# A change to a kernel

A Trainium2 kernel in raw Bass. Each change is traced through the code before it is run; then its result is given, and at the end why.

## The inputs

From the reference program:

~~~python
D_MODEL = 1024
BATCH = 1
SEQ = 256
DEPTH = 4
DEC_BATCH = 8
DEC_SEQ = 4
PAST_LEN = 2048
PAGE_SIZE = 128
N_MIXERS = 3
N_RWKV = (DEPTH + 2) // 3
N_GDN = (DEPTH + 1) // 3
N_HGRN = DEPTH // 3
N_VRES = N_RWKV - 1
RWKV_N = 64
RWKV_H = D_MODEL // RWKV_N
DECAY_LORA = 64
AAA_LORA = 64
MV_LORA = 32
GATE_LORA = 128
RWKV_LNX_EPS = 64e-5
GDN_H = 8
GDN_DK = 128
GDN_DV = 128
GDN_CONV = 4
GDN_CHUNK = 64
GDN_QK = GDN_H * GDN_DK
GDN_VD = GDN_H * GDN_DV
GDN_CONV_DIM = 2 * GDN_QK + GDN_VD
GDN_IN = GDN_CONV_DIM + GDN_VD + 2 * GDN_H
HGRN_DK = 128
HGRN_H = D_MODEL // HGRN_DK
HGRN_DV = D_MODEL // HGRN_H
HGRN_CHUNK = 32
HGRN_FK = HGRN_H * HGRN_DK
HGRN_VD = HGRN_H * HGRN_DV
HGRN_IN = 2 * HGRN_FK + 2 * HGRN_VD
D_FF = 2816
FFN_CONV = 3
NORM_EPS = 1e-6
L2_EPS = 1e-6
kernel_name = 'hybrid_rwkv7_gdn_hgrn2_convffn_step'
~~~

The reference program's inputs, by name, type and shape:

~~~text
x_prompt: float32 [1, 256, 1024]
x_sample: float32 [8, 4, 1024]
state_rwkv_shift: float32 [2, 8, 1024]
state_rwkv_wkv: float32 [2, 8, 16, 64, 64]
state_gdn_conv: float32 [1, 8, 3, 3072]
state_gdn_S: float32 [1, 8, 8, 128, 128]
state_hgrn_S: float32 [1, 8, 8, 128, 128]
state_ffn_conv: float32 [4, 8, 2, 5632]
norm_mix_pre: float32 [4, 1024]
norm_mix_post: float32 [4, 1024]
norm_ffn_pre: float32 [4, 1024]
norm_ffn_post: float32 [4, 1024]
rwkv_mix: float32 [2, 6, 1024]
rwkv_w_rkv: float32 [2, 3, 1024, 1024]
rwkv_w0: float32 [2, 1024]
rwkv_w1: float32 [2, 1024, 64]
rwkv_w2: float32 [2, 64, 1024]
rwkv_a0: float32 [2, 1024]
rwkv_a1: float32 [2, 1024, 64]
rwkv_a2: float32 [2, 64, 1024]
rwkv_v0: float32 [1, 1024]
rwkv_v1: float32 [1, 1024, 32]
rwkv_v2: float32 [1, 32, 1024]
rwkv_g1: float32 [2, 1024, 128]
rwkv_g2: float32 [2, 128, 1024]
rwkv_k_k: float32 [2, 1024]
rwkv_k_a: float32 [2, 1024]
rwkv_r_k: float32 [2, 16, 64]
rwkv_lnx_w: float32 [2, 1024]
rwkv_lnx_b: float32 [2, 1024]
rwkv_w_o: float32 [2, 1024, 1024]
gdn_w_in: float32 [1, 1024, 4112]
gdn_conv_w: float32 [1, 4, 3072]
gdn_a_log: float32 [1, 8]
gdn_dt_bias: float32 [1, 8]
gdn_norm_w: float32 [1, 128]
gdn_w_o: float32 [1, 1024, 1024]
hgrn_w_in: float32 [1, 1024, 4096]
hgrn_lb: float32 [4, 1024]
hgrn_norm_w: float32 [1, 128]
hgrn_w_o: float32 [1, 1024, 1024]
ffn_w_up: float32 [4, 1024, 5632]
ffn_conv_w: float32 [4, 3, 5632]
ffn_w_down: float32 [4, 2816, 1024]
~~~

## The kernel

This version passes the check below. Parts that the changes do not touch are left out, as marked.

~~~python
from contextlib import ExitStack
import concourse.bass as bass
from concourse import mybir
F32 = mybir.dt.float32
F32R = mybir.dt.float32r
U32 = mybir.dt.uint32
ALU = mybir.AluOpType
ACT = mybir.ActivationFunctionType
AX_X = mybir.AxisListType.X
P = 128
D = 1024
KC = D // P
NPR = 256
NB = 8
NT = 4
NS = NB * NT
T = NPR + NS
# ... lines 18 to 28 left out
RW_DECAY = 0.6065306597126334
# ... lines 30 to 66 left out
def build(nc, A, OUT):
    ctx = ExitStack()
    with ctx:
# ... lines 70 to 72 left out
        def sem(name):
            if name not in sems:
                sems[name] = ctx.enter_context(nc.semaphore(name))
            return sems[name]
# ... lines 77 to 80 left out
        arena = sb("arena", [P, 12 * SLOT])
# ... lines 82 to 98 left out
        ones = sb("ones", [P, P])
# ... lines 100 to 106 left out
        seg = sb("seg", [P, T])
# ... lines 108 to 125 left out
        cen = sb("cen", [P, 4, KC, 2])
        els = sb("els", [P, KC, NB])
# ... lines 128 to 135 left out
        bk = [bank[0][:, :], bank[1][:, :]] + [wide[i // 2][:, (i % 2) * 512:(i % 2 + 1) * 512] for i in range(6)]
# ... lines 137 to 141 left out
        X, H, SQ = act3("X"), act3("H"), act3("SQ")
        S = [act3(f"A{i}") for i in range(9)]
        MX = flat("H", 2)[:, 0:4096].rearrange("p (g m q t) -> p g m q t", g=2, m=4, q=4)
        T2 = flat("A0")[:, 0:2048].rearrange("p (g m q t) -> p g m q t", g=2, m=4, q=2)
        ARp = flat("A6", 2)[:, 0:4096].rearrange("p (c b q t) -> p c b q t", c=KC, b=2, q=2)
        ARs = flat("A6", 2)[:, 4096:4608].rearrange("p (c q t) -> p c q t", c=KC, q=2)
        filled = {"scalar": sem("filled_for_scalar"), "vector": sem("filled_for_vector")}
        drained = {"scalar": sem("drained_by_scalar"), "vector": sem("drained_by_vector")}
        landed = [sem(f"weights_landed{i}") for i in range(RING)]
        slab_used = sem("slab_used")
        told = {}
        seen = {}
        def signal(name):
            told[name] = told.get(name, 0) + 1
            return sem(name)
        def after(eng, name, n=1):
            seen[id(eng), name] = seen.get((id(eng), name), 0) + n
            return seen[id(eng), name]
        def after_dma(eng, name, n=1):
            return after(eng, name, 16 * n)
        mark = {}
# ... lines 163 to 167 left out
        def freed(b):
            if b not in holder:
                return sem("basics_ready"), 1
            e, k = holder[b]
            return drained[e], k + 1
        def result(e, *banks):
            k = n_filled[e]
            n_filled[e] += 1
            (act_bank if e == "scalar" else vec_bank).append(banks[0])
            for b in banks:
                holder[b] = (e, k)
            return k
# ... lines 180 to 249 left out
        def span(lead):
            return lead + NPR + NB * (lead + NT)
        def buf(n, lead):
            return flat("A5", 2)[:, n * span(lead):(n + 1) * span(lead)]
        def split(ap, lead):
            return ap[:, lead:lead + NPR], ap[:, lead + NPR:lead + NPR + NB * (lead + NT)].rearrange(
                "p (b t) -> p b t", b=NB)[:, :, lead:lead + NT]
# ... lines 257 to 262 left out
        def _(pe):
# ... lines 264 to 278 left out
            def linear_slab(w, rhs, tiles, key, ready=None, k_rows=P, nk=KC, m=P):
                for q in range(tiles):
                    b = lin_bank()
                    pe.wait_ge(*freed(b))
                    for k in range(nk):
                        if ready and q == 0:
                            pe.wait_ge(sem(ready), after(pe, ready))
                        mm = nc.tensor.matmul(bk[b][0:m, 0:T], w(k, q), rhs(k), start=(k == 0), stop=(k == nk - 1))
                    mm.then_inc(filled["scalar"], 1)
# ... lines 288 to 294 stand in the diff
                        b = lin_bank()
                        pe.wait_ge(*freed(b))
                        for k in range(KC):
                            if s == 0 and q == 0:
                                pe.wait_ge(sem(ready), after(pe, ready))
                            cols_ = slice(q * P, (q + 1) * P)
                            mm = three(bk[b][:, 0:T], wh[:, k, cols_], wl[:, k, cols_],
                                       act3r(x_hi)[:, k, :], act3r(x_lo)[:, k, :], k == 0, k == KC - 1)
# ... lines 303 to 308 stand in the diff
                state["slab"] += 1
                pe.wait_ge(sem("hi_ready"), after(pe, "hi_ready"))
# ... lines 311 to 313 left out
                        for w in (w_hi[:, hi_slot(n), :], w_lo[:, n % RING, :])]
            def three(out, wh, wl, xh, xl, first, last):
# ... lines 316 to 329 stand in the diff
                    b = 4 + c % 2
                    pe.wait_ge(*freed(b))
                    mm = nc.tensor.matmul(bk[b][:, 0:T], weights[:, :], src[:, c, :], start=True, stop=True)
                    mm.then_inc(filled[consumer], 1)
                    result(consumer, b)
            def turn(dst, src, n, base=0):
                return nc.tensor.transpose(dst, src, ident[base:base + n, base:base + n])
# ... lines 337 to 345 left out
            def conv_state_out(rows):
                pe.wait_ge(sem("last_saved"), after(pe, "last_saved"))
                for q in range(3):
                    b = 6 + q % 2
                    pe.wait_ge(*freed(b))
                    for i in range(3):
                        mm = turn(bk[b][0:rows, i * P:(i + 1) * P], last[:, 3 * q + i, 0:rows], P)
# ... lines 353 to 359 stand in the diff
                        wh, wl = split_slab()
                        for q in range(2):
                            b = lin_bank()
                            pe.wait_ge(*freed(b))
                            for k in range(KC):
# ... lines 365 to 367 left out
                                mm = three(bk[b][:, 0:T], wh[:, k, cols_], wl[:, k, cols_],
                                           act3r("A4")[:, k, :], act3r("H")[:, k, :], k == 0, k == KC - 1)
# ... lines 370 to 372 left out
                for m in range(4):
# ... lines 374 to 377 left out
                    for s in range(3):
# ... lines 379 to 388 left out
                                    done = result("scalar", bs[q])
                            kt += 1
# ... lines 391 to 398 stand in the diff
                    for g in range(2):
                        yb, pb = lvl_banks(g)
# ... lines 401 to 428 left out
                for _ in between:
                    pass
# ... lines 431 to 437 stand in the diff
                square_linear(4, "A6", "A4", ("v", j), "mix_split")
                if j:
# ... lines 440 to 450 left out
                square_linear(4, "A5", "A2", ("k", j), "mix_split")
                mark["mix_used", j, 1] = mark[("k", j), 7]
                square_linear(4, "A6", "A1", ("r", j), "mix_split")
# ... lines 454 to 461 left out
                for c in range(KC):
                    linear_slab(lambda k, q: sl2[0:64, c * P:(c + 1) * P], lambda k: lora[0:64, :], 1, ("w2", j, c), nk=1)
# ... lines 464 to 480 left out
                pe.wait_ge(sem("shift_saved"), after(pe, "shift_saved"))
# ... lines 482 to 489 left out
                for r in range(4):
# ... lines 491 to 516 left out
                    for b in range(2):
# ... lines 518 to 544 left out
                        for g in range(2):
# ... lines 546 to 550 left out
                            if b:
                                nc.tensor.matmul(bk[bb][:, 0:P], sp[:, g, :], ARp[:, c, b, 1, :],
# ... lines 553 to 575 left out
                for c in range(KC):
# ... lines 577 to 579 left out
                    pe.wait_ge(*freed(b))
                    mm = nc.tensor.matmul(bk[b][:, 0:T], bones[:, :], S[5][:, c, :], start=True, stop=True)
# ... lines 582 to 589 stand in the diff
                pe.wait_ge(sem("sample_state_in"), after_dma(pe, "sample_state_in", 2))
                pe.wait_ge(*freed(0))
# ... lines 592 to 596 left out
                for q, src in enumerate((V_, K_, B_)):
                    mm = turn(bk[1][0:NS, q * P:(q + 1) * P], src[:, c, NPR:T], P)
# ... lines 599 to 601 left out
                for hh in range(2):
                    rows = slice(64 * hh, 64 * hh + 64)
                    rhs = ARs[rows, c].rearrange("p q t -> p (q t)")
# ... lines 605 to 635 left out
                for hh in range(2):
# ... lines 637 to 640 left out
                    for b in range(NB):
                        mm = nc.tensor.matmul(o[:, b * NT:(b + 1) * NT], sst[:, 0, b * 64:(b + 1) * 64],
                                              rms_[:, hh, b * NT:(b + 1) * NT], start=False, stop=(b == NB - 1))
# ... lines 644 to 656 left out
                for q in range(2):
                    pe.wait_ge(*freed(1 - q))
                    for i in range(4):
                        b = 4 * q + i
                        mm = turn(bk[1 - q][0:64, i * P:(i + 1) * P], sst[:, 1, b * 64:(b + 1) * 64], P)
# ... lines 662 to 668 stand in the diff
                linear_slab(lambda k, q: w[:, k, 0:8], lambda k: H[:, k, :], 1, "gbeta", m=8)
                i = linear_slab(lambda k, q: w[:, k, 8:16], lambda k: H[:, k, :], 1, "gdecay", m=8)
                free_after(filled["scalar"], i + 1)
                conv_state_out(72)
                tile_stats(ones, "square_ready")
                tile_stats(ones, "square_ready")
# ... lines 675 to 682 left out
                for h in range(8):
                    b = 4 + h % 2
                    pe.wait_ge(*freed(b))
                    mm = nc.tensor.matmul(bk[b][:, 0:T], ident[0:8, h:h + 1].to_broadcast([8, P]), g8[:, 2, :], start=True, stop=True)
# ... lines 687 to 689 left out
                Q, K, V, QG = S[1], S[4], S[2], S[7]
                for r in range(2):
                    kt, ks, masked = {}, [0, 0], [0, 0]
                    for g in range(2):
                        for hh in range(2):
                            h = 4 * r + 2 * g + hh
                            pe.wait_ge(*freed(hh))
                            for q, (src, b) in enumerate(((V, 0), (K, 0), (V, 1), (K, 1))):
                                mm = turn(bk[hh][:, q * P:(q + 1) * P], src[:, h, b * P:(b + 1) * P], P)
# ... lines 699 to 758 left out
                            mm.then_inc(filled["vector"], 1)
                            ks[g] = mark["gstate", r, b, g] = result("vector", bb)
# ... lines 761 to 768 stand in the diff
                for q, src in enumerate((V, K)):
                    mm = turn(bk[0][0:NS, q * P:(q + 1) * P], src[:, h, NPR:T], P)
# ... lines 771 to 800 left out
                for b in range(NB):
                    mm = nc.tensor.matmul(bk[0][:, b * NT:(b + 1) * NT], sraw[:, b * P:(b + 1) * P],
                                          QG[:, h, NPR + b * NT:NPR + (b + 1) * NT], start=False, stop=(b == NB - 1))
# ... lines 804 to 808 left out
                    nc.tensor.matmul(bk[1 - q], tms[:, 1, :], vms[:, q, :], start=True, stop=True).then_inc(filled["vector"], 1)
                    mark["sraw", "gdn", h] = result("vector", 1 - q)
# ... lines 811 to 817 stand in the diff
                    pe.wait_ge(sem("level_operands"), after(pe, "level_operands"))
                    q_, k_ = (Q, K) if l == 0 else (QL, KL)
# ... lines 820 to 836 left out
                AT = flat("A1")[:, 0:2048].rearrange("p (h b t) -> p h b t", h=8, b=2)
                ATS = flat("A1")[0:NS, 2048:2304].rearrange("p (h t) -> p h t", h=8)
                for h in range(8):
                    g = h % 2
                    pe.wait_ge(*freed(g))
                    for q, (src, b) in enumerate(((V, 0), (KD, 0), (V, 1), (KD, 1))):
                        mm = turn(bk[g][:, q * P:(q + 1) * P], src[:, h, b * P:(b + 1) * P], P)
# ... lines 844 to 846 left out
                    for q, src in enumerate((V, KD)):
                        mm = turn(bk[2 + g][0:NS, q * P:(q + 1) * P], src[:, h, NPR:T], P)
# ... lines 849 to 917 left out
        def _(act):
# ... lines 919 to 922 left out
            def fn(out, in_, f, bias=0.0, scale=1.0):
                if f == ACT.Copy and not isinstance(bias, float):
                    f = ACT.Identity
                return nc.scalar.activation(out, in_, f, bias=bias, scale=scale)
            def squares(src, hear_name=None):
                for c in range(KC):
                    if hear_name:
                        act.wait_ge(sem(hear_name), after(act, hear_name))
                    fn(SQ[:, c, :], src[:, c, :], ACT.Square).then_inc(signal("square_ready"), 1)
            def rms():
                act.wait_ge(filled["scalar"], take())
                fn(rstd[:, :], bk4(n_taken["n"]), ACT.Ln, bias=eps[:, 0:1], scale=1.0 / D).then_inc(drained["scalar"], 1)
                act.wait_ge(drained["scalar"], n_taken["n"])
                fn(rstd[:, :], rstd[:, :], ACT.Exp, scale=-0.5).then_inc(signal("rstd_ready"), 1)
                act.wait_ge(sem("rstd_ready"), told["rstd_ready"])
# ... lines 938 to 972 left out
            def head_rstd(dst, scale, e):
# ... lines 974 to 977 left out
                fn(dst, dst, ACT.Exp, scale=-0.5).then_inc(signal("rk_ready"), 1)
# ... lines 979 to 999 left out
            def ffn(i):
# ... lines 1001 to 1003 left out
                for c in range(KC):
                    act.wait_ge(sem("h_to_split"), after(act, "h_to_split"))
                    fn(act3r("A4")[:, c, :], H[:, c, :], ACT.Copy).then_inc(signal("x_hi"), 1)
                lead = FW - 1
                def gate(p):
                    for q in range(2):
                        act.wait_ge(sem("gate_conv"), after(act, "gate_conv"))
                        cv = buf(4 + (p % 2) * 4 + 2 + q, lead)[:, 0:NPR + NB * (lead + NT)]
# ... lines 1012 to 1037 left out
                for s in range(2, 12):
                    split_hi(n0 + 2 * FPAIR + s)
                    if s % 3 == 1:
# ... lines 1041 to 1048 stand in the diff
                fn(sout[0:72, 0:P], psb()[0:72, 0:P], ACT.Copy).then_inc(drained["scalar"], 1)
                act.wait_ge(drained["scalar"], n_taken["n"])
                o = sem("sample_state_out")
# ... lines 1052 to 1064 left out
            def rwkv(j):
# ... lines 1066 to 1074 left out
                if j:
# ... lines 1076 to 1078 left out
                    for c in range(KC):
                        evac(SQ[:, c, :], ACT.Sigmoid, pcol("v0", 0, c))
# ... lines 1081 to 1096 left out
                squares(S[0], "kk_raw")
                head_rstd(S[1], 1.0, 0)
# ... lines 1099 to 1108 stand in the diff
                for r in range(4):
                    for g in range(2):
# ... lines 1111 to 1157 left out
                for c in range(KC):
                    act.wait_ge(drained["vector"], mark["mean", j, c] + 1)
                    fn(SQ[:, c, :], S[5][:, c, :], ACT.Square).then_inc(signal("square_ready"), 1)
# ... lines 1161 to 1164 left out
            def gdn():
# ... lines 1166 to 1201 left out
                fn(g8[:, 2, :], g8[:, 2, :], ACT.Exp, scale=-1.0).then_inc(signal("scalar_chain"), 1)
# ... lines 1203 to 1215 left out
                fn(neg[0:NS, 2, :], tb[0:NS, 2, 8:16], ACT.Exp).then_inc(signal("scalar_chain"), 1)
# ... lines 1217 to 1223 left out
                fn(S[3], S[6], ACT.Exp).then_inc(signal("eg_ready"), 1)
                act.wait_ge(sem("eg_ready"), told["eg_ready"])
                hear_conv_out()
                for r in range(2):
# ... lines 1228 to 1232 left out
                    for g in range(2):
                        act.wait_ge(sem("exponents_ready"), after(act, "exponents_ready"))
                        fn(ysb[:, g, :], ysb[:, g, :], ACT.Exp).then_inc(signal("decays_exp"), 1)
                        act.wait_ge(sem("decays_exp"), told["decays_exp"])
                    for g in range(2):
                        for hh in range(2):
                            h = 4 * r + 2 * g + hh
                            act.wait_ge(sem("sample_exponents"), after(act, "sample_exponents"))
                            fn(ms[:, 1, 0, :], ms[:, 1, 0, :], ACT.Exp).then_inc(signal("sample_decays"), 1)
# ... lines 1242 to 1281 left out
            def hgrn():
# ... lines 1283 to 1294 left out
                fn(S[5], S[3], ACT.Exp).then_inc(signal("exp_cumulated"), 1)
                act.wait_ge(sem("exp_cumulated"), told["exp_cumulated"])
                act.wait_ge(sem("to_end_ready"), after(act, "to_end_ready"))
                fn(S[6], S[6], ACT.Exp).then_inc(signal("exp_to_end"), 1)
                act.wait_ge(sem("exp_to_end"), told["exp_to_end"])
                for l in range(1, LEVELS + 1):
# ... lines 1301 to 1304 left out
                    fn(e, e, ACT.Exp, scale=-1.0).then_inc(signal("distance_exp"), 1)
# ... lines 1306 to 1332 left out
            def rows_in(n, r0, src):
                act.dma_start(stage[r0:r0 + src.shape[0], n * P:(n + 1) * P], src).then_inc(sem("params_landed"), 16)
# ... lines 1335 to 1362 left out
            fn(gpar[:, 2:3], gpar[:, 0:1], ACT.Exp).then_inc(signal("scalar_chain"), 1)
# ... lines 1364 to 1367 left out
            fn(lb[:, 0:4, :], lb[:, 0:4, :], ACT.Exp).then_inc(signal("lb_exp"), 1)
# ... lines 1369 to 1410 left out
        def _(dve):
            V = nc.vector
# ... lines 1413 to 1421 left out
            def tt(out, a, b, op=ALU.mult):
                return V.tensor_tensor(out, a, b, op)
            def ts(out, a, s1, s2=None, o0=ALU.mult, o1=None):
                if s2 is None:
                    return V.tensor_scalar(out, a, s1, None, o0)
                return V.tensor_scalar(out, a, s1, s2, o0, o1)
# ... lines 1428 to 1439 left out
            def split_tiles(make, full, hi, lo, name):
                for step in range(KC + 2):
                    if step < KC:
                        make(step).then_inc(signal("tile_made"), 1)
                    if 1 <= step <= KC:
                        dve.wait_ge(sem("tile_made"), after(dve, "tile_made"))
                        V.tensor_copy(act3r(hi)[:, step - 1, :], full[:, step - 1, :]).then_inc(signal("tile_hi"), 1)
                    if step >= 2:
                        dve.wait_ge(sem("tile_hi"), after(dve, "tile_hi"))
                        tt(act3r(lo)[:, step - 2, :], full[:, step - 2, :], act3r(hi)[:, step - 2, :],
                           ALU.subtract).then_inc(signal(name), 1)
            def split_lo(n):
                dve.wait_ge(sem("hi_ready"), after(dve, "hi_ready"))
                raw = ring[:, n % RING, 0:slab_size(n)]
                tt(w_lo[:, n % RING, 0:slab_size(n)], raw, w_hi[:, hi_slot(n), 0:slab_size(n)],
                   ALU.subtract).then_inc(signal("lo_ready"), 1)
            def post_norm(kind, i, out=S[3], scratch=SQ):
                dve.wait_ge(sem("rstd_ready"), after(dve, "rstd_ready"))
                for c in range(KC):
                    stt(scratch[:, c, :], out[:, c, :], pcol(kind, i, c), rstd[:, :]).then_inc(signal("vector_chain"), 1)
                    dve.wait_ge(sem("vector_chain"), told["vector_chain"])
                    tt(X[:, c, :], X[:, c, :], scratch[:, c, :], ALU.add).then_inc(signal("x_ready"), 1)
                dve.wait_ge(sem("x_ready"), told["x_ready"])
            def conv(n_in, n_out, width, coef, name):
# ... lines 1464 to 1466 left out
                ts(o[:, 0:n], e[:, 0:n], coef(0)).then_inc(signal("vector_chain"), 1)
                dve.wait_ge(sem("vector_chain"), told["vector_chain"])
# ... lines 1469 to 1472 left out
                        dve.wait_ge(sem("vector_chain"), told["vector_chain"])
                ins.then_inc(signal(name), 1)
                dve.wait_ge(sem(name), told[name])
            def ffn(i):
# ... lines 1477 to 1480 left out
                for c in range(KC):
                    dve.wait_ge(sem("x_hi"), after(dve, "x_hi"))
                    tt(act3r("H")[:, c, :], H[:, c, :], act3r("A4")[:, c, :], ALU.subtract).then_inc(signal("x_split"), 1)
                lead = FW - 1
                y = flat("A0", 3)[:, 0:FC * T].rearrange("p (c t) -> p c t", c=FC)
                def product(p):
                    for q in range(2):
# ... lines 1488 to 1491 left out
                        def seqs(ap):
                            return ap[:, lead + NPR:span(lead)].rearrange("p (b t) -> p b t", b=NB)[:, :, 0:NT]
                        tt(d[:, NPR:T].rearrange("p (b t) -> p b t", b=NB), seqs(a), seqs(g)).then_inc(signal("y_made"), 1)
                        dve.wait_ge(sem("y_made"), told["y_made"])
                def hidden_lo(p):
                    for kt in (2 * p, 2 * p + 1):
                        dve.wait_ge(sem("y_hi"), after(dve, "y_hi"))
                        tt(y_lo(kt), y[:, kt, :], y_hi(kt), ALU.subtract).then_inc(signal("y_ready"), 1)
# ... lines 1500 to 1517 left out
            def blocks(ap):
                return ap[:, :, 0:NPR].rearrange("p c (b t) -> p c b t", b=2)
            def seqs(ap):
                return ap[:, :, NPR:T].rearrange("p c (b t) -> p c b t", b=NB)
            def invert(between):
                for l in range(LEVELS):
                    for g in range(2):
# ... lines 1525 to 1527 left out
                        if l == 0:
                            tt(T2[:, g, :, 0, :], y, mask).then_inc(signal("vector_chain"), 1)
                            dve.wait_ge(sem("vector_chain"), told["vector_chain"])
                            tt(T2[:, g, :, 0, :], ident[:, None, :].to_broadcast([P, 4, P]), T2[:, g, :, 0, :],
                               ALU.subtract).then_inc(drained["vector"], 1)
# ... lines 1533 to 1538 left out
                    for g in range(2):
# ... lines 1540 to 1543 left out
                        tt(t, t, new, ALU.subtract).then_inc(drained["vector"], 1)
# ... lines 1545 to 1548 left out
            def start_inverse(g):
                tt(T2[:, g, :, 1, :], MX[:, g, :, 0, :], upp[:, 0:1, :].to_broadcast([P, 4, P])).then_inc(signal("vector_chain"), 1)
                dve.wait_ge(sem("vector_chain"), told["vector_chain"])
                tt(T2[:, g, :, 1, :], ident[:, None, :].to_broadcast([P, 4, P]), T2[:, g, :, 1, :],
                   ALU.subtract).then_inc(signal("vector_chain"), 1)
                dve.wait_ge(sem("vector_chain"), told["vector_chain"])
            def rwkv(j):
# ... lines 1556 to 1561 left out
                tt(Dx[:, :, 1:NPR], H[:, :, 0:NPR - 1], H[:, :, 1:NPR], ALU.subtract)
                ts(Dx[:, :, 0:1], H[:, :, 0:1], -1.0)
                tt(seqs(Dx)[:, :, :, 1:NT], seqs(H)[:, :, :, 0:NT - 1], seqs(H)[:, :, :, 1:NT], ALU.subtract)
                tt(seqs(Dx)[:, :, :, 0], shiftT[:, j].rearrange("p b c -> p c b"), seqs(H)[:, :, :, 0], ALU.subtract).then_inc(signal("vector_chain"), 1)
                dve.wait_ge(sem("vector_chain"), told["vector_chain"])
                for i, s in enumerate(MIX_ORDER):
                    if i >= 2:
                        dve.wait_ge(filled["scalar"], mark["mix_used", j, i - 2] + 1)
                    def mixture(c):
                        return stt(M[i % 2][:, c, :], Dx[:, c, :], pcol("mix", j * 6 + s, c), H[:, c, :], ALU.mult, ALU.add)
                    if i < 3:
                        split_tiles(mixture, M[i % 2], ("A6", "A5", "A6")[i], ("A4", "A2", "A1")[i], "mix_split")
# ... lines 1574 to 1578 left out
                    if j and i == 2:
                        dve.wait_ge(drained["scalar"], mark[("v2", j, KC - 1), 0] + 1)
                        dve.wait_ge(sem("v_first_back"), 16)
                        tt(S[7], S[8], S[3], ALU.subtract).then_inc(signal("vector_chain"), 1)
                        dve.wait_ge(sem("vector_chain"), told["vector_chain"])
                        tt(S[7], S[7], SQ).then_inc(signal("vector_chain"), 1)
                        dve.wait_ge(sem("vector_chain"), told["vector_chain"])
                        tt(S[3], S[3], S[7], ALU.add).then_inc(signal("v_mixed"), 1)
                        dve.wait_ge(sem("v_mixed"), told["v_mixed"])
                dve.wait_ge(sem("mix_ready"), told["mix_ready"])
                K, B, KK, Vv, R = S[4], S[1], S[0], S[3], S[5]
                for c in range(KC):
# ... lines 1591 to 1596 stand in the diff
                    ins = ts(S[2][:, c, :], S[7][:, c, :], pcol("k_a", j, c), omka[:, j, c:c + 1], ALU.mult, ALU.add)
                ins.then_inc(signal("vector_chain"), 1)
                dve.wait_ge(sem("vector_chain"), told["vector_chain"])
                tt(K, K, S[2]).then_inc(signal("vector_chain"), 1)
                dve.wait_ge(sem("vector_chain"), told["vector_chain"])
                dve.wait_ge(sem("rk_ready"), after(dve, "rk_ready"))
                tt(KK, KK, S[1]).then_inc(signal("vector_chain"), 1)
# ... lines 1604 to 1638 stand in the diff
                if j:
                    dve.wait_ge(sem("prompt_state_out"), 16 * 32)
                V.memset(sp[:, :, :], 0.0)
                V.memset(ams[:, :, :, :], 0.0)
                V.memset(rms_[:, :, :], 0.0)
                tt(B, B, H).then_inc(signal("operands_ready"), 1)
                dve.wait_ge(sem("operands_ready"), told["operands_ready"])
                for r in range(4):
# ... lines 1647 to 1654 left out
                    for b in range(2):
                        for g in range(2):
                            dve.wait_ge(filled["vector"], take())
                            V.tensor_copy(rs[:, g, 0:P], psb()[:, 0:P]).then_inc(drained["vector"], 1)
                            dve.wait_ge(drained["vector"], n_taken["n"])
                        for g in range(2):
                            c = 2 * r + g
                            dve.wait_ge(filled["vector"], take())
                            if b:
                                ts(sp[:, g, :], sp[:, g, :], cen[:, 2, c, 1:2]).then_inc(signal("vector_chain"), 1)
                                dve.wait_ge(sem("vector_chain"), told["vector_chain"])
                            for hh in range(2):
                                rows = slice(64 * hh, 64 * hh + 64)
                                src = psb()[rows, hh * 64:hh * 64 + 64]
                                if b:
                                    ins = stt(sp[rows, g, rows], src, cen[rows, 2, c, 1:2], sp[rows, g, rows],
                                              ALU.mult, ALU.add)
                                else:
                                    ins = ts(sp[rows, g, rows], src, cen[rows, 2, c, 0:1], cen[rows, 1, c, 1:2],
                                             ALU.mult, ALU.mult)
                            ins.then_inc(drained["vector"], 1)
                            dve.wait_ge(drained["vector"], n_taken["n"])
                for c in range(KC):
                    dve.wait_ge(filled["vector"], take())
                    stt(S[5][:, c, :], psb()[:, 0:T], -1.0 / 64, S[5][:, c, :], ALU.mult, ALU.add).then_inc(drained["vector"], 1)
                    dve.wait_ge(drained["vector"], n_taken["n"])
                split_lo(plan.index(("rwo", j, 0)))
                split_lo(plan.index(("rwo", j, 1)))
                dve.wait_ge(sem("rk_ready"), after(dve, "rk_ready"))
                tt(S[5], S[5], H).then_inc(signal("vector_chain"), 1)
                dve.wait_ge(sem("vector_chain"), told["vector_chain"])
# ... lines 1686 to 1688 left out
                dve.wait_ge(sem("vector_chain"), told["vector_chain"])
                tt(S[5], S[5], S[2], ALU.add).then_inc(signal("vector_chain"), 1)
                dve.wait_ge(sem("vector_chain"), told["vector_chain"])
# ... lines 1692 to 1696 left out
            def rwkv_sample(j, c):
# ... lines 1698 to 1711 left out
                V.tensor_copy(us[:, 0, :], psb()[0:NS, 0:P]).then_inc(drained["vector"], 1)
# ... lines 1713 to 1716 left out
                for hh in range(2):
# ... lines 1718 to 1725 left out
                    tt(sst[rows, 1, :], psb()[rows, :], sst[rows, 0, :], ALU.add).then_inc(drained["vector"], 1)
# ... lines 1727 to 1734 left out
                        dve.wait_ge(sem("vector_chain"), told["vector_chain"])
                yield
            def nilpotent():
                dve.wait_ge(filled["vector"], take())
                V.tensor_copy(us[:, 1, :], psb()[0:NS, 0:P]).then_inc(drained["vector"], 1)
# ... lines 1740 to 1742 left out
                tt(us[:, 2, :], psb()[0:NS, 0:P], us[:, 0, :], ALU.add).then_inc(drained["vector"], 1)
# ... lines 1744 to 1746 left out
                tt(us[:, 3, :], psb()[0:NS, 0:P], us[:, 2, :], ALU.subtract).then_inc(drained["vector"], 1)
                dve.wait_ge(drained["vector"], n_taken["n"])
            def gdn():
# ... lines 1750 to 1766 left out
                stt(g8[:, 1, :], g8[:, 1, :], 0.0, g8[:, 2, :], ALU.max, ALU.add).then_inc(signal("vector_chain"), 1)
                dve.wait_ge(sem("vector_chain"), told["vector_chain"])
                ts(g8[:, 1, :], g8[:, 1, :], gpar[:, 2:3]).then_inc(signal("vector_chain"), 1)
                dve.wait_ge(sem("vector_chain"), told["vector_chain"])
                V.tensor_tensor_scan(g8[:, 2, :], seg[0:8, :], g8[:, 1, :], 0.0, ALU.mult, ALU.add).then_inc(signal("decay_ready"), 1)
# ... lines 1772 to 1775 left out
                dve.wait_ge(sem("vector_chain"), told["vector_chain"])
                dve.wait_ge(sem("rk_ready"), after(dve, "rk_ready"))
                tt(K, K, SQ).then_inc(signal("qk_done"), 1)
# ... lines 1779 to 1782 left out
                for r in range(2):
# ... lines 1784 to 1798 left out
                        dve.wait_ge(sem("vector_chain"), told["vector_chain"])
# ... lines 1800 to 1808 left out
                    for b in range(2):
# ... lines 1810 to 1827 left out
                        for g in range(2):
# ... lines 1829 to 1833 left out
                            for hh in range(2):
                                h = 4 * r + 2 * g + hh
                                src, st = psb()[:, hh * P:(hh + 1) * P], (sp, spo)[hh][:, g, :]
# ... lines 1837 to 1846 left out
                split_tiles(product, S[5], "A1", "A5", "mixer_out")
# ... lines 1848 to 1856 left out
                dve.wait_ge(sem("vector_chain"), told["vector_chain"])
# ... lines 1858 to 1861 left out
            def sample_update(decay):
# ... lines 1863 to 1866 left out
                tt(o3, s3, decay.to_broadcast([P, NB, P])).then_inc(signal("vector_chain"), 1)
                dve.wait_ge(sem("vector_chain"), told["vector_chain"])
                for q in range(2):
# ... lines 1870 to 1872 left out
                    tt(o, o, psb(), ALU.add).then_inc(drained["vector"], 1)
                    dve.wait_ge(drained["vector"], n_taken["n"])
                state["out"] += 16
            def gdn_sample(h):
                Q, K, Vv, QG, EG, GR = S[1], S[4], S[2], S[7], S[3], S[6]
                ts(ms[:, 1, 0, :], GR[0:NS, h, NPR:T], tb[0:NS, 2, 8 + h:9 + h], 0.0, ALU.subtract, ALU.min).then_inc(signal("sample_exponents"), 1)
                dve.wait_ge(sem("sample_exponents"), told["sample_exponents"])
                tt(ams[:, 0], K[:, h, None, NPR:T].to_broadcast([P, NB, NS]), bmask[:, :, :]).then_inc(signal("spread_ready"), 1)
# ... lines 1881 to 1885 left out
                dve.wait_ge(sem("vector_chain"), told["vector_chain"])
                V.reduce_sum(ed[0:NS, 2, 0:1], ms[:, 1, 1, :], AX_X).then_inc(signal("vector_chain"), 1)
                dve.wait_ge(sem("vector_chain"), told["vector_chain"])
# ... lines 1889 to 1895 left out
                stt(us[:, 0, :], psb()[0:NS, 0:P], neg[0:NS, 2, h:h + 1], tms[:, 0, :], ALU.mult, ALU.add).then_inc(drained["vector"], 1)
# ... lines 1897 to 1899 left out
                ts(us[:, 3, :], us[:, 3, :], tb[0:NS, 2, h:h + 1], -1.0, ALU.mult, ALU.mult).then_inc(signal("x_scaled"), 1)
                dve.wait_ge(sem("x_scaled"), told["x_scaled"])
                ts(us[:, 1, :], us[:, 3, :], ed[0:NS, 2, 0:1]).then_inc(signal("vector_chain"), 1)
                dve.wait_ge(sem("vector_chain"), told["vector_chain"])
# ... lines 1904 to 1907 left out
            def hgrn():
# ... lines 1909 to 1920 left out
                dve.wait_ge(sem("vector_chain"), told["vector_chain"])
                ts(K, F, -1.0, 1.0, ALU.mult, ALU.add).then_inc(signal("f_ready"), 1)
# ... lines 1923 to 1932 left out
                tt(seqs(KD), seqs(G)[:, :, :, NT - 1:NT].to_broadcast([P, KC, NB, NT]), seqs(G), ALU.subtract).then_inc(signal("to_end_ready"), 1)
# ... lines 1934 to 1936 left out
                V.tensor_copy(els[:, :, :], seqs(QG)[:, :, :, NT - 1]).then_inc(signal("vector_chain"), 1)
                dve.wait_ge(sem("vector_chain"), told["vector_chain"])
                tt(QG, QG, Q).then_inc(signal("vector_chain"), 1)
                dve.wait_ge(sem("vector_chain"), told["vector_chain"])
# ... lines 1941 to 1958 left out
                for l in range(LEVELS + 1):
# ... lines 1960 to 1972 left out
                    if l < LEVELS:
# ... lines 1974 to 1976 left out
                        tt(SQ[:, :, 0:w], K[:, :, 0:w], E[:, :, 0:w]).then_inc(signal("level_operands"), 1)
# ... lines 1978 to 1997 left out
            dve.wait_ge(sem("vector_chain"), told["vector_chain"])
            tt(lb[:, 7, :], logits[:, 2, :], logits[:, 3, :], ALU.max).then_inc(signal("vector_chain"), 1)
            dve.wait_ge(sem("vector_chain"), told["vector_chain"])
            tt(lb[:, 6, :], lb[:, 6, :], lb[:, 7, :], ALU.max).then_inc(signal("vector_chain"), 1)
            dve.wait_ge(sem("vector_chain"), told["vector_chain"])
            tt(lb[:, 0:4, :], logits, lb[:, 6:7, :].to_broadcast([P, 4, KC]), ALU.subtract).then_inc(signal("lb_shifted"), 1)
            dve.wait_ge(sem("lb_shifted"), told["lb_shifted"])
            dve.wait_ge(sem("lb_exp"), after(dve, "lb_exp"))
            tt(lb[:, 4, :], lb[:, 1, :], lb[:, 2, :], ALU.add).then_inc(signal("vector_chain"), 1)
            dve.wait_ge(sem("vector_chain"), told["vector_chain"])
            tt(lb[:, 6, :], lb[:, 0, :], lb[:, 3, :], ALU.add).then_inc(signal("vector_chain"), 1)
            dve.wait_ge(sem("vector_chain"), told["vector_chain"])
            tt(lb[:, 6, :], lb[:, 6, :], lb[:, 4, :], ALU.add).then_inc(signal("vector_chain"), 1)
            dve.wait_ge(sem("vector_chain"), told["vector_chain"])
            V.reciprocal(lb[:, 7, :], lb[:, 6, :]).then_inc(signal("vector_chain"), 1)
            dve.wait_ge(sem("vector_chain"), told["vector_chain"])
            tt(lb[:, 4, :], lb[:, 4, :], lb[:, 7, :]).then_inc(signal("vector_chain"), 1)
            dve.wait_ge(sem("vector_chain"), told["vector_chain"])
            ts(lb[:, 5, :], lb[:, 4, :], -1.0, 1.0, ALU.mult, ALU.add).then_inc(signal("vector_chain"), 1)
            dve.wait_ge(sem("vector_chain"), told["vector_chain"])
# ... lines 2018 to 2020 left out
            dve.wait_ge(sem("vector_chain"), told["vector_chain"])
# ... lines 2022 to 2031 left out
        def _(pool):
            G = nc.gpsimd
            def select(dst, pattern, base, mult, op=ALU.is_ge, fill=0.0):
                G.affine_select(out=dst, in_=dst, compare_op=op, fill=fill, base=base, pattern=pattern,
                                     channel_multiplier=mult).then_inc(signal("gpsimd_chain"), 1)
# ... lines 2037 to 2056 left out
            for l in range(1, LEVELS + 1):
# ... lines 2058 to 2065 left out
                if l == 2:
                    for q in range(4):
                        G.tensor_tensor(samp4[:, q, :], mask4[0:NS, q, 0:NS], cur[0:NS, 0:NS], ALU.mult).then_inc(signal("gpsimd_chain"), 1)
# ... lines 2069 to 2071 left out
                    G.tensor_copy(lastm[:, NT - 1:NS:NT], cur[0:NS, NT - 1:NS:NT]).then_inc(signal("gpsimd_chain"), 1)
                    pool.wait_ge(sem("gpsimd_chain"), told["gpsimd_chain"])
                G.tensor_tensor(upp[:, l - 1, :], cur, old, ALU.subtract).then_inc(signal("gpsimd_chain"), 1)
# ... lines 2075 to 2077 left out
                G.tensor_tensor(upp[:, l - 1, :], upp[:, l - 1, :], mask4[:, 0, :], ALU.mult).then_inc(signal("gpsimd_chain"), 1)
                pool.wait_ge(sem("gpsimd_chain"), told["gpsimd_chain"])
                G.tensor_tensor(low[:, l - 1, :], low[:, l - 1, :], upp[:, l - 1, :], ALU.subtract).then_inc(signal("gpsimd_chain"), 1)
                pool.wait_ge(sem("gpsimd_chain"), told["gpsimd_chain"])
            G.memset(seg[:, :], 1.0).then_inc(signal("gpsimd_chain"), 1)
            pool.wait_ge(sem("gpsimd_chain"), told["gpsimd_chain"])
            G.memset(seg[:, 0:NPR:P], 0.0).then_inc(signal("gpsimd_chain"), 1)
            pool.wait_ge(sem("gpsimd_chain"), told["gpsimd_chain"])
            G.memset(seg[:, NPR:T:NT], 0.0).then_inc(signal("gpsimd_chain"), 1)
# ... lines 2087 to 2095 left out
            G.memset(same[:, 0, 0:1], 1.0).then_inc(signal("masks_ready"), 1)
            pool.wait_ge(sem("masks_ready"), told["masks_ready"])
# ... lines 2098 to 2104 left out
            def load_hist(src):
                sample_free()
                pool.dma_start(sraw[0:src.shape[1] * src.shape[2] // P, :].rearrange("r (b f) -> r b f", b=NB),
                               src.rearrange("b w (c f) -> (w c) b f", f=P)).then_inc(sem("hist_landed"), 16)
# ... lines 2109 to 2113 left out
            def history(lead, rows, layer, tiles):
# ... lines 2115 to 2129 left out
                def save(i):
# ... lines 2131 to 2136 left out
                    G.tensor_copy(lv[:, 1:NB + 1, :, c], s[:, :, NT:NT + lead]).then_inc(signal("saved"), 1)
# ... lines 2138 to 2144 left out
                for i in range(len(tiles) - 4, len(tiles)):
                    pool.wait_ge(sem(tiles[i][4]), after(pool, tiles[i][4]))
                G.memset(same[:, 0, 0:1], 0.0).then_inc(signal("last_saved"), 1)
                pool.wait_ge(sem("last_saved"), told["last_saved"])
            def rwkv(j):
                pool.wait_ge(sem("h_whole"), after(pool, "h_whole"))
                G.tensor_copy(spo_flat[:, 0:8], H[:, :, NPR - 1])
                G.tensor_copy(spo_flat[:, 8:72].rearrange("p (b c) -> p c b", b=NB),
                                         H[:, :, NPR + NT - 1:T:NT]).then_inc(signal("shift_saved"), 1)
                pool.wait_ge(sem("shift_saved"), told["shift_saved"])
# ... lines 2155 to 2162 left out
            def heads(src, kind):
                for h in range(8):
                    sample_free()
                    pool.dma_start(sraw[:, :].rearrange("p (b v) -> p b v", b=NB),
                                   src[0, :, h].rearrange("b k v -> k b v")).then_inc(sem("sample_state_in"), 16)
# ... lines 2168 to 2179 left out
        def _(sync):
# ... lines 2181 to 2184 left out
            for n, key in enumerate(plan):
# ... lines 2186 to 2188 left out
                for dst, src in slab_parts(key, ring[:, n % RING, :]):
                    sync.dma_start(dst, src).then_inc(landed[n % RING], 16)
# ... lines 2191 to 2209 left out
    arrays, ins, outs = {}, {}, {}
# ... lines 2211 to 2213 left out
        ins[name] = nc.dram_tensor(f"in_{name}", a.shape, mybir.dt.from_np(a.dtype), kind="ExternalInput").ap()
# ... lines 2215 to 2220 left out
~~~

## The check

Each version is built for the chip and then run in the instruction-level simulator with its race detector on. The run must end, and the outputs must be finite and agree with the reference within bounds. A version can fail by a data race, a semaphore race, a deadlock, NaN or inf, wrong values, a read of memory that it has not written, or a refusal by the build. The simulator fills memory that was never written with NaN and refuses most reads of bytes that still belong to an earlier tile.

## Change 1, to the kernel above

~~~diff
--- before.py
+++ after.py
@@ -288,7 +288,7 @@
                     i = result("scalar", b)
                     mark[key, q] = i
                 return i
-            def square_linear(keys, x_hi, x_lo, name, ready):
+            def square_linear(keys, x_hi, x_lo, name, ready, stat=None):
                 for s in range(keys):
                     wh, wl = split_slab()
                     for q in range(2):
@@ -303,6 +303,10 @@
                         mm.then_inc(filled["scalar"], 1)
                         mark[name, 2 * s + q] = i = result("scalar", b)
                     free_after(filled["scalar"], i + 1)
+                    if stat is not None and s:
+                        norm_stat(stat, (2 * s - 2, 2 * s - 1))
+                if stat is not None:
+                    norm_stat(stat, (KC - 2, KC - 1))
                 return i
             def split_slab():
                 n = state["slab"]
@@ -316,14 +320,16 @@
                 nc.tensor.matmul(out, wh, xh, start=first, stop=False)
                 nc.tensor.matmul(out, wh, xl, start=False, stop=False)
                 return nc.tensor.matmul(out, wl, xh, start=False, stop=last)
-            def norm_stat(weights, n, src=SQ):
+            def norm_stat(n, tiles=range(KC), src=SQ):
                 b = 4 + n % 2
-                pe.wait_ge(*freed(b))
-                for c in range(KC):
+                if 0 in tiles:
+                    pe.wait_ge(*freed(b))
+                for c in tiles:
                     pe.wait_ge(sem("square_ready"), after(pe, "square_ready"))
-                    mm = nc.tensor.matmul(bk[b][:, 0:T], weights[:, :], src[:, c, :], start=(c == 0), stop=(c == KC - 1))
-                mm.then_inc(filled["scalar"], 1)
-                result("scalar", b)
+                    mm = nc.tensor.matmul(bk[b][:, 0:T], ones[:, :], src[:, c, :], start=(c == 0), stop=(c == KC - 1))
+                if KC - 1 in tiles:
+                    mm.then_inc(filled["scalar"], 1)
+                    result("scalar", b)
             def tile_stats(weights, ready, consumer="scalar", src=SQ):
                 for c in range(KC):
                     pe.wait_ge(sem(ready), after(pe, ready))
@@ -353,7 +359,7 @@
                     mm.then_inc(filled["scalar"], 1)
                     result("scalar", b)
             def ffn(i):
-                norm_stat(ones, 1)
+                norm_stat(1)
                 load_hist(88, i)
                 for p in range(FPAIR):
                     for half in range(2):
@@ -391,8 +397,10 @@
                         if s < 2:
                             free_by(mm)
                     free_after(filled["scalar"], done + 1)
+                    if m:
+                        norm_stat(0, (2 * m - 2, 2 * m - 1), H)
+                norm_stat(0, (KC - 2, KC - 1), H)
                 conv_state_out(88)
-                norm_stat(ones, 0, H)
             def levels(masked, between):
                 ky, kp = [0, 0], list(masked)
                 for l in range(LEVELS):
@@ -431,7 +439,7 @@
                 for g in range(2):
                     pe.wait_ge(drained["vector"], kp[g] + 1)
             def rwkv(j):
-                norm_stat(ones, 0)
+                norm_stat(0)
                 M = [S[1], S[2]]
                 def mixed(i):
                     return lambda k: M[i % 2][:, k, :]
@@ -582,8 +590,7 @@
                     mm.then_inc(filled["vector"], 1)
                     mark["mean", j, c] = result("vector", b)
                 tile_stats(bones, "square_ready")
-                square_linear(4, "A1", "A5", ("rwo", j), "mixer_out")
-                norm_stat(ones, 1)
+                square_linear(4, "A1", "A5", ("rwo", j), "mixer_out", stat=1)
             spo_flat = spo[:, :, :].rearrange("p a b -> p (a b)")
             def rwkv_sample(j, c):
                 K_, B_, V_ = S[4], S[1], S[3]
@@ -662,7 +669,7 @@
                     mm.then_inc(filled["scalar"], 1)
                     result("scalar", 1 - q)
             def gdn():
-                norm_stat(ones, 0)
+                norm_stat(0)
                 load_hist(72, "gdn")
                 square_linear(16, "A3", "A0", "gin", "h_split")
                 w = slab()[:, 0:128].rearrange("p (k n) -> p k n", k=8)
@@ -761,8 +768,7 @@
                 tile_norm_out("gwo")
             def tile_norm_out(name):
                 tile_stats(ones, "square_ready")
-                square_linear(4, "A1", "A5", name, "mixer_out")
-                norm_stat(ones, 1)
+                square_linear(4, "A1", "A5", name, "mixer_out", stat=1)
             def gdn_sample(h):
                 Q, K, V, QG = S[1], S[4], S[2], S[7]
                 pe.wait_ge(*freed(0))
@@ -811,7 +817,7 @@
             def gstate(g, hh):
                 return (sp if hh == 0 else spo)[:, g, :]
             def hgrn():
-                norm_stat(ones, 0)
+                norm_stat(0)
                 square_linear(16, "A3", "H", "hin", "h_split")
                 Q, K, V, QG, KD, QL, KL = S[0], S[2], S[4], S[5], S[6], H, SQ
                 for l in range(LEVELS + 1):
@@ -1041,8 +1047,8 @@
                         m = (s - 4) // 3
                         out_projection((2 * m, 2 * m + 1), S[4], H)
                 out_projection((6, 7), S[4], H)
+                rms()
                 conv_state_out(OUT["prompt_ffn_conv"][i], OUT["sample_ffn_conv"][i], 88, 2)
-                rms()
             def shift_out(j):
                 act.wait_ge(filled["scalar"], take())
                 hear_state_out()
@@ -1099,10 +1105,10 @@
                 act.wait_ge(sem("ge_ready"), after(act, "ge_ready"))
                 fn(cen[:, 1], cen[:, 0], ACT.Exp).then_inc(signal("scalar_chain"), 1)
                 act.wait_ge(sem("scalar_chain"), told["scalar_chain"])
-                fn(SQ, SQ, ACT.Exp).then_inc(signal("e_excl"), 1)
+                fn(S[2], S[2], ACT.Exp).then_inc(signal("e_excl"), 1)
                 act.wait_ge(sem("e_excl"), told["e_excl"])
                 act.wait_ge(sem("a_done"), after(act, "a_done"))
-                fn(SQ, H, ACT.Exp).then_inc(signal("e_incl"), 1)
+                fn(S[0], H, ACT.Exp).then_inc(signal("e_incl"), 1)
                 act.wait_ge(sem("e_incl"), told["e_incl"])
                 fn(H, H, ACT.Exp, scale=-1.0).then_inc(signal("e_neg"), 1)
                 act.wait_ge(sem("e_neg"), told["e_neg"])
@@ -1591,6 +1597,20 @@
                     dve.wait_ge(drained["scalar"], mark[("k", j), KC - 1] + 1)
                     ins = ts(KK[:, c, :], K[:, c, :], pcol("k_k", j, c))
                     ins.then_inc(signal("kk_raw"), 1)
+                dve.wait_ge(drained["scalar"], mark[("w2", j, KC - 1), 0] + 1)
+                ts(S[6], S[6], -RW_DECAY).then_inc(signal("vector_chain"), 1)
+                dve.wait_ge(sem("vector_chain"), told["vector_chain"])
+                if not j:
+                    dve.wait_ge(sem("masks_ready"), after(dve, "masks_ready"))
+                dve.wait_ge(sem("shift_saved"), after(dve, "shift_saved"))
+                for c in range(KC):
+                    ins = V.tensor_tensor_scan(H[:, c, :], seg[:, :], S[6][:, c, :], 0.0, ALU.mult, ALU.add)
+                ins.then_inc(signal("vector_chain"), 1)
+                dve.wait_ge(sem("vector_chain"), told["vector_chain"])
+                V.tensor_copy(cen[:, 0], H[:, :, 63:NPR:128]).then_inc(signal("vector_chain"), 1)
+                dve.wait_ge(sem("vector_chain"), told["vector_chain"])
+                tt(blocks(H), blocks(H), cen[:, 0][:, :, :, None].to_broadcast([P, KC, 2, P]), ALU.subtract).then_inc(signal("vector_chain"), 1)
+                dve.wait_ge(sem("vector_chain"), told["vector_chain"])
                 dve.wait_ge(drained["scalar"], mark[("a2", j, KC - 1), 0] + 1)
                 dve.wait_ge(filled["scalar"], mark["mix_used", j, 5] + 1)
                 for c in range(KC):
@@ -1604,35 +1624,22 @@
                 dve.wait_ge(sem("vector_chain"), told["vector_chain"])
                 tt(B, KK, S[7]).then_inc(signal("vector_chain"), 1)
                 dve.wait_ge(sem("vector_chain"), told["vector_chain"])
+                tt(S[2], H, S[6], ALU.subtract).then_inc(signal("ge_ready"), 1)
                 for c in range(KC):
                     stt(SQ[:, c, :], R[:, c, :], pcol("r_k", j, c), K[:, c, :]).then_inc(signal("bonus_product"), 1)
-                ts(S[6], S[6], -RW_DECAY).then_inc(signal("vector_chain"), 1)
-                dve.wait_ge(sem("vector_chain"), told["vector_chain"])
-                if not j:
-                    dve.wait_ge(sem("masks_ready"), after(dve, "masks_ready"))
-                for c in range(KC):
-                    ins = V.tensor_tensor_scan(H[:, c, :], seg[:, :], S[6][:, c, :], 0.0, ALU.mult, ALU.add)
-                ins.then_inc(signal("vector_chain"), 1)
-                dve.wait_ge(sem("vector_chain"), told["vector_chain"])
+                dve.wait_ge(sem("e_excl"), after(dve, "e_excl"))
+                tt(ARp[:, :, :, 0, :], blocks(KK), blocks(S[2]))
+                tt(ARs[:, :, 0, :], KK[:, :, NPR:T], S[2][:, :, NPR:T]).then_inc(signal("a_done"), 1)
+                dve.wait_ge(sem("a_done"), told["a_done"])
                 for c in range(KC):
                     dve.wait_ge(filled["vector"], take())
                     tt(S[2][:, c, :], psb()[:, 0:T], Vv[:, c, :]).then_inc(drained["vector"], 1)
                     dve.wait_ge(drained["vector"], n_taken["n"])
-                V.tensor_copy(cen[:, 0], H[:, :, 63:NPR:128]).then_inc(signal("vector_chain"), 1)
-                dve.wait_ge(sem("vector_chain"), told["vector_chain"])
-                tt(blocks(H), blocks(H), cen[:, 0][:, :, :, None].to_broadcast([P, KC, 2, P]), ALU.subtract).then_inc(signal("vector_chain"), 1)
-                dve.wait_ge(sem("vector_chain"), told["vector_chain"])
-                tt(SQ, H, S[6], ALU.subtract).then_inc(signal("ge_ready"), 1)
-                dve.wait_ge(sem("ge_ready"), told["ge_ready"])
-                dve.wait_ge(sem("e_excl"), after(dve, "e_excl"))
-                tt(ARp[:, :, :, 0, :], blocks(KK), blocks(SQ))
-                tt(ARs[:, :, 0, :], KK[:, :, NPR:T], SQ[:, :, NPR:T]).then_inc(signal("a_done"), 1)
-                dve.wait_ge(sem("a_done"), told["a_done"])
                 dve.wait_ge(sem("e_incl"), after(dve, "e_incl"))
-                tt(ARp[:, :, :, 1, :], blocks(R), blocks(SQ))
-                tt(ARs[:, :, 1, :], R[:, :, NPR:T], SQ[:, :, NPR:T])
-                V.tensor_copy(cen[:, 2], SQ[:, :, 127:NPR:128])
-                V.tensor_copy(els[:, :, :], seqs(SQ)[:, :, :, NT - 1]).then_inc(signal("vector_chain"), 1)
+                tt(ARp[:, :, :, 1, :], blocks(R), blocks(S[0]))
+                tt(ARs[:, :, 1, :], R[:, :, NPR:T], S[0][:, :, NPR:T])
+                V.tensor_copy(cen[:, 2], S[0][:, :, 127:NPR:128])
+                V.tensor_copy(els[:, :, :], seqs(S[0])[:, :, :, NT - 1]).then_inc(signal("vector_chain"), 1)
                 dve.wait_ge(sem("vector_chain"), told["vector_chain"])
                 dve.wait_ge(sem("e_neg"), after(dve, "e_neg"))
                 tt(K, K, H)
~~~

### Trace

1. The hunks in order.
 - `square_linear` gains `stat`. After slabs s = 1, 2, 3 it runs part of `norm_stat`, and the rest follows the loop.
 - `norm_stat(n, tiles, src)` opens bank `4 + n % 2` at tile 0 and records a result at tile 7. Its weights are always `ones`.
 - `ffn` (PE): the stat on bank 4 over H is spread over m and now precedes `conv_state_out(88)`.
 - `rwkv`, `gdn`, `hgrn`: calls are renamed. The two output projections use `stat=1`, bank 5.
 - `ffn` (ACT): `rms()` moves before `conv_state_out`.
 - `rwkv` (ACT): `e_excl` works in S[2] and `e_incl` writes S[0], where both used SQ.
 - `rwkv` (DVE): scaling, scan and centring move ahead of the a2 wait, with new waits on w2 and `shift_saved`. `ge_ready`, `e_excl` and `a_done` move ahead of the bonus drains.

2. Stat tile arithmetic. With `keys=4`, s=0 runs nothing, s=1 gives (0, 1), s=2 gives (2, 3), s=3 gives (4, 5), and the tail gives (6, 7). `start` is true only at c=0 and `stop` only at c=7. There are eight waits on `square_ready`, as before. `result("scalar", b)` comes after linear results 0 to 7, so ACT's take order in a mixer is unchanged.

3. Could an early stat wait deadlock in `ffn`? ACT splits s = 2..11 and runs `out_projection` after s=4 (m=0), 7 (m=1) and 10 (m=2), with (6, 7) last. PE uses three slabs per m. After m=1, which uses slabs 3 to 5, PE waits for the squares of tiles 0 and 1. ACT makes those before it splits slab 5, and they need only m=0's results. After m=2, tiles 2 and 3 come from ACT's work before it splits slab 8. After m=3, tiles 4 and 5 need m=2's results, already issued, and tiles 6 and 7 need m=3's. `free_after(filled["scalar"], done + 1)` stands before each stat, so slabs are released first. No cycle is formed.

4. The same question in the mixers: after s=1 PE wants squares 0 and 1. If ACT made squares only after evacuating all eight tiles, PE would stop before s=2. ACT's lines there are left out. The printed helper `out_projection((2 * m, 2 * m + 1), S[4], H)` takes tile pairs and a square destination, so a pairwise loop fits. No printed line shows otherwise.

5. Could another group start in the open stat bank? The bank is 5 in mixers and 4 in `ffn`, and `holder` changes only at tile 7, so `freed` would not protect it meanwhile. The definition of `lin_bank` and the choice of `bs` are left out. `norm_stat` and both printed per-tile stats use 4 and 5, and `conv_state_out` uses 6 and 7. Per the Trainium skill's PSUM page, `first_mm` clears written-bits only inside its own 2 KiB bank, so a group in another bank does no harm. A clash depends on unseen lines; this remains a risk.

6. ACT order in `ffn`. PE now records the stat, then three conv-state results. ACT now runs `rms()`, then `conv_state_out`. The orders agree, and `rms` indexes with `bk4(n_taken["n"])`; the body of `bk4` is left out. PE issues `conv_state_out` before the next layer's `norm_stat`.

7. Early use of H in `rwkv`: does anyone still read the normed H? DVE's mixtures are finished by `dve.wait_ge(sem("mix_ready"), told["mix_ready"])`. Pool copies H columns and signals `shift_saved` once per layer. The new wait counts 1 for j=0 and 2 for j=1, and pool's copy needs only `h_whole` on the printed lines. The WAR hazard is closed.

8. S[6] at its new place. The w2 output is awaited by `mark[("w2", j, KC - 1), 0] + 1`. `linear_slab` sets `mark[key, q]` with key `("w2", j, c)` and one tile, so the name exists, and PE is traced first. `seg` is covered by `masks_ready` when j=0. Scaling, scan, `cen` copy and subtraction each have a `vector_chain` wait between them.

9. S[2]. `ts(S[2], S[7], ...)` follows the `mix_used` 5 wait, so PE has left M[1]. `tt(K, K, S[2])` is waited for before `tt(S[2], H, S[6], subtract)` signals `ge_ready`. ACT waits for that, exponentiates S[2] in place and signals `e_excl`. DVE reads S[2] into ARp and ARs, waits on `a_done`, and only then writes S[2] with the bonus. Each handover is ordered.

10. ARp overlays A6 and A7: 4096 + 512 = 4608 = 2 × 2304 floats. The first ARp write therefore destroys S[6] and S[7]. S[7]'s last read, `tt(B, KK, S[7])`, is waited for. S[6]'s last read is the `ge_ready` instruction, and `e_excl` follows ACT's wait on it. Both reads are complete.

11. S[0] as `e_incl`. ACT writes it after `a_done`, which follows both KK reads. ACT's own squares of S[0] precede `rk_ready`. DVE reads S[0] after `e_incl` into ARp, ARs, `cen[:, 2]` and `els`, then waits on `vector_chain`. T2 lies over A0 and is first written in the inversion, after `operands_ready`. KK is not named after `a_done` on the printed lines, and T2 already required it to be dead.

12. SQ now holds only the bonus products until PE has read them. Formerly DVE drained all eight bonus results before overwriting SQ. Now nothing overwrites SQ until MX, and the drains precede `operands_ready`. The earlier squares in SQ have been read by the time `rk_ready` is awaited.

13. New cycle? PE's bonus products may stall at c=2 until DVE drains bank 4, and DVE now waits first for `e_excl`. ACT reaches `ge_ready` directly after `head_rstd`, with no PE result in between. `head_rstd` needs the squares' statistics, and DVE's `rk_ready` wait already precedes the products. ACT then waits only for `a_done`, which DVE sends before draining, so every wait is met.

14. H for ACT: `e_incl` reads H, its completion is waited for, then `e_neg` rewrites H. DVE's last read of H before that is the `ge_ready` subtraction. ACT rewrites H only after `a_done`, so this is ordered.

15. Weighing. The riskiest access with full evidence is `fn(S[0], H, ACT.Exp)` over KK, closed by ACT's `a_done` wait. What remains is the open stat bank against unseen bank choices, where a clash would break the open group, and the unseen mixer order on ACT, where a clash would hang. No printed line produces either fault, so the forecast is a pass.

Verdict before the run: it passes the check (chance of passing: 75 in 100).

### Result

The version passed the check.

## Why change 1 passed

A near version failed with a data race:

~~~text
RaceCondition: Single-core race (core 0)
WRITE(arena) without proper synchronization with prior op READ(arena) which is Pool instruction #83, but this WRITE is only synchronized with Pool instructions through #82.
Prior Instruction I-29117 :  PL TensorCopy wait:S[h_whole]>=1 out=[dt.float32@spo_set:[[256, 128], [1, 8]]] in=[dt.float32@arena_set+2559:[[27648, 128], [288, 8]]] 
[cut]
~~~

From that version to this one:

~~~diff
--- before.py
+++ after.py
@@ -1603,4 +1603,5 @@
                 if not j:
                     dve.wait_ge(sem("masks_ready"), after(dve, "masks_ready"))
+                dve.wait_ge(sem("shift_saved"), after(dve, "shift_saved"))
                 for c in range(KC):
                     ins = V.tensor_tensor_scan(H[:, c, :], seg[:, :], S[6][:, c, :], 0.0, ALU.mult, ALU.add)
~~~

The most fragile place is the scan `V.tensor_tensor_scan(H[:, c, :], seg[:, :], S[6][:, c, :], ...)`, which the change moves ahead of DVE's `rk_ready` wait. Pool still has to read the normed H: `G.tensor_copy(spo_flat[:, 0:8], H[:, :, NPR - 1])`, then the strided sample copy that signals `shift_saved`. The line that keeps the order is `dve.wait_ge(sem("shift_saved"), after(dve, "shift_saved"))`, placed before the scan.

The near version differs by that line alone. Its message names the Pool copy as the unprotected read: arena offset 2559 = 2304 + 255, that is H at column NPR - 1, in 8 steps of 288. The writer is cut from the message; it is likely the scan. The write was ordered only through Pool #82, likely by `masks_ready`.

The first Pool copy carries no increment. The second does, and both start at partition 0, so each Q7 core handles its own share of both in order; completion of the second covers the first. The rule, from the code and the message: a write must wait for another engine's earlier read.

In the kernel before the change the scan stood after the `rk_ready` wait. That likely carried the order through PE, which waits for `shift_saved`, but the connecting lines are left out.

On a chip. No chip run of this version is shown, and a pass in the simulator leaves that open.

The trace in hindsight. Step 7 decided it: it found Pool's H copy and the new `shift_saved` wait. It did not note that the first copy carries no increment and is covered by the second.

Step 13, "ACT then waits only for `a_done`", is false: on the printed lines ACT also waits on its own `scalar_chain`, `e_excl` and `e_incl`. Those are met by its own instructions, so the no-cycle finding stands.

Steps 4 and 5 rested on left-out lines: ACT's square order in the mixers, and `lin_bank` and `bs` against the open stat bank. The pass settles both doubts for the simulator only. Step 11's claim on T2's first write also leans on calls not printed.

To carry over. When a change moves an in-place overwrite of a buffer ahead of a wait, list every other engine that still reads the old contents, and check that a wait on that reader's completion precedes the new place.
